# A change to a kernel

A Trainium2 kernel in Tile. Each change is traced through the code before it is run; then its result is given, and at the end why.

## The reference

~~~python
import numpy as np
def setup_inputs():
    batch, seq, dim, out_dim = 16, 1024, 512, 768
    return {
        "x": np.random.randn(batch, seq, dim).astype(np.float32),
        "gamma": np.ones(dim, dtype=np.float32),
        "weight": np.random.randn(dim, out_dim).astype(np.float32) * 0.1,
        "eps": np.float32(1e-5),
    }
def reference(x: np.ndarray, gamma: np.ndarray, weight: np.ndarray,
              eps: float) -> np.ndarray:
    rms = np.sqrt(np.mean(x ** 2, axis=-1, keepdims=True) + eps)
    x_norm = x / rms * gamma
    return np.matmul(x_norm, weight).astype(np.float32)
import numpy as _np_drawn
_drawn = setup_inputs
def setup_inputs():
    _np_drawn.random.seed(186132697)
    return _drawn()
~~~

## The kernel

This version passes the check below.

~~~python
from contextlib import ExitStack
import concourse.bass as bass
import concourse.tile as tile
from concourse import bass_utils, mybir
from concourse._compat import with_exitstack
from concourse.masks import make_identity
from concourse import _compat as _cc
_cc.warn_once_per_call_stack = lambda *a, **k: None
if hasattr(_cc, "log"):
    _cc.log.warn_once_per_call_stack = lambda *a, **k: None
F32 = mybir.dt.float32
BF16 = mybir.dt.bfloat16
AF = mybir.ActivationFunctionType
@with_exitstack
def kernel_body(
    ctx: ExitStack,
    tc: tile.TileContext,
    x: bass.AP,
    gamma: bass.AP,
    weight: bass.AP,
    eps: float,
    out: bass.AP,
):
    nc = tc.nc
    P = 128
    x = x.flatten_outer_dims()
    out = out.flatten_outer_dims()
    N, D = x.shape
    _, O = out.shape
    K = D // P
    NT = N // P
    NP = NT // 2
    XG, OG = 16, 8
    AHEAD = 20
    WIDE = 512
    def stretches(group, parts):
        first, size, i = {}, {}, 0
        for g in range(NT // group):
            for n in parts.get(g, [group]):
                for t in range(i, i + n):
                    first[t], size[t] = i, n
                i += n
        return first, size
    last = NT // OG - 1
    x_first, x_size = stretches(XG, {0: [2, 2, 4, 8], **{g: [8, 8] for g in (1, 4, 5, 6, 7)}})
    o_first, o_size = stretches(OG, {0: [2, 2, 4], 1: [4, 4], last: [4, 4]})
    def rows(ap, i, n):
        base, t = (x_first[i], x_size[i]) if i < XG else (i - i % XG, XG)
        return ap[base * P:(base + t) * P, :].rearrange("(p t) d -> p t d", t=t)[:, i - base:i - base + n, :]
    singles = ctx.enter_context(tc.tile_pool(name="singles", bufs=1))
    xin = ctx.enter_context(tc.tile_pool(name="xin", bufs=2))
    xbp = ctx.enter_context(tc.tile_pool(name="xb", bufs=4))
    junk = ctx.enter_context(tc.tile_pool(name="junk", bufs=2))
    stats = ctx.enter_context(tc.tile_pool(name="stats", bufs=4))
    xt_pool = ctx.enter_context(tc.tile_pool(name="xt", bufs=4))
    quad_in = ctx.enter_context(tc.tile_pool(name="quad_in", bufs=2))
    quad_out = ctx.enter_context(tc.tile_pool(name="quad_out", bufs=2))
    tpsum = ctx.enter_context(tc.tile_pool(name="tpsum", bufs=2, space=bass.MemoryType.PSUM))
    opsum = ctx.enter_context(tc.tile_pool(name="opsum", bufs=3, space=bass.MemoryType.PSUM))
    outp = ctx.enter_context(tc.tile_pool(name="out", bufs=3))
    x_tiles, xb_tiles, tp_tiles, rstd_of, xT_tiles, o_tiles, norm_sums = {}, {}, {}, {}, {}, {}, {}
    def held(tiles, group, i, n=1):
        return tiles[i // group][:, i % group:i % group + n, :]
    def load(i):
        if i // XG not in x_tiles:
            x_tiles[i // XG] = xin.tile([P, XG, D], F32, name="xt")
        nc.sync.dma_start(out=held(x_tiles, XG, i, x_size[i]), in_=rows(x, i, x_size[i]))
    starts = [i for i in range(NT) if x_first[i] == i]
    def load_until(i):
        while starts and starts[0] < i:
            load(starts.pop(0))
    def cast(i, engine, n=1):
        if i // 2 not in xb_tiles:
            xb_tiles[i // 2] = xbp.tile([P, 2, D], BF16, name="xb")
        engine.tensor_copy(out=xb_tiles[i // 2][:, i % 2:i % 2 + n, :], in_=held(x_tiles, XG, i, n))
    def square(i, ssq):
        jk = junk.tile([P, D], BF16, name="jk")
        nc.scalar.activation(out=jk, in_=held(x_tiles, XG, i)[:, 0, :], func=AF.Square, accum_out=ssq)
    def root(i, n, ssq):
        rms = stats.tile([P, 4], F32, name="rms")
        nc.scalar.activation(out=rms[:, :n], in_=ssq[:, :n], func=AF.Sqrt, scale=1.0 / D, bias=eps_sb)
        rstd = stats.tile([P, 4], F32, name="rstd")
        nc.vector.reciprocal(out=rstd[:, :n], in_=rms[:, :n])
        for t in range(n):
            rstd_of[i + t] = rstd[:, t:t + 1]
    def norms(i, n):
        ssq = stats.tile([P, 4], F32, name="ssq")
        for t in range(n):
            square(i + t, ssq[:, t:t + 1])
        root(i, n, ssq)
    def norms_by_four(j):
        if j % 2:
            norm_sums[j] = stats.tile([P, 4], F32, name="ssq")
        ssq = norm_sums[j - (j + 1) % 2]
        for t in range(2):
            square(2 * j + t, ssq[:, 2 * (1 - j % 2) + t:2 * (1 - j % 2) + t + 1])
        if j % 2 == 0:
            root(2 * j - 2, 4, ssq)
        elif j == NP - 1:
            root(2 * j, 2, ssq)
    def transpose_word(j, t, h):
        if j not in tp_tiles:
            tp_tiles[j] = tpsum.tile([P, 2, 2, P], F32, name="tp")
        words = xb_tiles[j].rearrange("p a d -> p (a d)").bitcast(F32)
        lo = t * (D // 2) + h * P
        nc.tensor.transpose(out=tp_tiles[j][:, t, h, :], in_=words[:, lo:lo + P], identity=ident_f)
    def evac(j, t=0, n=2):
        if j not in xT_tiles:
            xT_tiles[j] = xt_pool.tile([P, 2, 2, P, 2], BF16, name="xT")
        src = tp_tiles.pop(j).rearrange("p t h m -> p t (h m)").bitcast(BF16)
        dst = xT_tiles[j].rearrange("p t h m c -> p t (h m c)")
        nc.vector.tensor_copy(out=dst[:, t:t + n, :], in_=src[:, t:t + n, :])
    def transpose_tile(i):
        for h in range(2):
            transpose_word(i // 2, i % 2, h)
        evac(i // 2, i % 2, 1)
    B = 32
    quads, quad_moves = {}, []
    def quad_of(j):
        return j // 2 if (2 * j) % XG >= XG - 4 and 2 * j >= XG else None
    def cast_quad(q):
        quads[q] = quad_in.tile([P, 4, D], BF16, name="xq")
        nc.gpsimd.tensor_copy(out=quads[q], in_=held(x_tiles, XG, 4 * q, 4))
        turned = quad_out.tile([P, 4, 2, P, 2], BF16, name="xTq")
        for n in range(2):
            xT_tiles[2 * q + n] = turned[:, 2 * n:2 * n + 2]
        words = quads.pop(q).rearrange("p t d -> p (t d)").bitcast(F32).rearrange("p (a w) -> p a w", w=P)
        out_words = turned.rearrange("p t h m c -> p (t h m c)").bitcast(F32).rearrange("p (a m) -> p a m", m=P)
        for tokens in range(0, P, B):
            for features in range(0, P, B):
                quad_moves.append((out_words[features:features + B, :, tokens:tokens + B],
                                   words[tokens:tokens + B, :, features:features + B]))
    def move_quad(n):
        for _ in range(min(n, len(quad_moves))):
            dst, src = quad_moves.pop(0)
            nc.vector.transpose(out=dst, in_=src)
    def scale(engine, dst, src, r):
        if engine is nc.scalar:
            nc.scalar.mul(out=dst, in_=src, mul=r)
        else:
            nc.vector.tensor_single_scalar(out=dst, in_=src, scalar=r, op=mybir.AluOpType.mult)
    def accumulator():
        return opsum.tile([P, 2, WIDE], F32, name="ops").rearrange("p a b -> p (a b)")
    def out_tile(i):
        if i // OG not in o_tiles:
            o_tiles[i // OG] = outp.tile([P, OG, O], F32, name="ot")
        return o_tiles[i // OG][:, i % OG, :]
    def store(i):
        first, n = o_first[i], o_size[i]
        if i == first + n - 1:
            nc.sync.dma_start(out=rows(out, first, n), in_=held(o_tiles, OG, first, n))
    def matmul(i, k, acc, lo, hi):
        nc.tensor.matmul(out=acc[:, lo:hi], lhsT=xT_tiles[i // 2][:, i % 2, k // 2, :, k % 2], rhs=w_bf[:, k, lo:hi],
                         start=(k == 0), stop=(k == K - 1))
    def matmuls(i, acc, ks, feed=None):
        for k in ks:
            matmul(i, k, acc, 0, WIDE)
            if feed:
                feed()
            matmul(i, k, acc, WIDE, O)
    def finish_tile(i, acc, engine):
        scale(engine, out_tile(i), acc[:, :O], rstd_of[i])
        store(i)
    def feeder(pairs, gaps, alone=False):
        queue = [(j, t, h) for j in pairs for t in range(2) for h in range(2)]
        calls = iter(gaps)
        def feed():
            for _ in range(next(calls)):
                j, t, h = queue.pop(0)
                transpose_word(j, t, h)
                if alone and h == 1:
                    evac(j, t, 1)
                elif (t, h) == (1, 1):
                    evac(j)
        return feed
    with tc.manual_schedule():
        g_row = singles.tile([2, P, 2], F32)
        nc.scalar.dma_start(out=g_row, in_=gamma.rearrange("(h w c) -> h w c", w=P, c=2))
        nc.scalar.preload_act_table(AF.Sqrt)
        wv = weight.rearrange("(h w c) o -> w h (c o)", w=P, c=2)
        w_f32 = singles.tile([P, K, O], F32)
        def load_weights(h):
            nc.sync.dma_start(out=w_f32[:, 2 * h:2 * h + 2, :].rearrange("p c o -> p (c o)"), in_=wv[:, h, :])
        load_until(2)
        load_weights(0)
        load_weights(1)
        load_until(2 * XG)
        for _ in range(20):
            nc.sync.drain()
        warm = singles.tile([P, WIDE], BF16)
        nc.vector.memset(warm, 0.0)
        eps_sb = singles.tile([P, 1], F32)
        nc.vector.memset(eps_sb, float(eps))
        ident_f = singles.tile([P, P], F32)
        make_identity(nc, ident_f)
        spare = accumulator()
        def warm_up(n):
            for _ in range(n):
                nc.tensor.matmul(out=spare[:, :WIDE], lhsT=warm[:, :P], rhs=warm, start=True, stop=True)
        w_bf = singles.tile([P, K, O], BF16)
        def weights(k, engine, lo=0, hi=O):
            scale(engine, w_bf[:, k, lo:hi], w_f32[:, k, lo:hi], g_sb[:, k % 2, k // 2:k // 2 + 1])
        warm_up(6)
        gp = tpsum.tile([P, 2, 2], F32, name="tp")
        for c in range(2):
            nc.tensor.transpose(out=gp[:, c, :], in_=g_row[:, :, c], identity=ident_f[:2, :2])
        g_sb = singles.tile([P, 2, 2], F32)
        nc.vector.tensor_copy(out=g_sb, in_=gp)
        cast(0, nc.gpsimd)
        cast(1, nc.gpsimd)
        cast(2, nc.gpsimd, 2)
        norms(0, 2)
        warm_up(4)
        transpose_tile(0)
        transpose_tile(1)
        warm_up(2)
        weights(0, nc.vector, 0, WIDE)
        weights(0, nc.vector, WIDE, O)
        weights(1, nc.scalar)
        acc = [accumulator() for _ in range(2)]
        for i in range(2):
            matmuls(i, acc[i], [0, 1])
        weights(2, nc.vector)
        weights(3, nc.scalar)
        norms(2, 2)
        cast(4, nc.gpsimd)
        cast(5, nc.gpsimd)
        matmuls(0, acc[0], [2, 3])
        finish_tile(0, acc[0], nc.scalar)
        matmuls(1, acc[1], [2, 3], feeder([1], [2, 2], alone=True))
        finish_tile(1, acc[1], nc.vector)
        cast(6, nc.gpsimd, 2)
        mid, one, two, both = ([0, 0, 1, 1, 0, 1, 1, 0], [1, 1, 0, 1, 1, 0, 0, 0], [1, 0, 1, 0, 1, 0, 1, 0],
                               [1, 1, 1, 1, 1, 1, 1, 1])
        for j in range(1, NP):
            load_until((2 * j + AHEAD + XG - 1) // XG * XG)
            if j + 3 < NP and quad_of(j + 3) is None:
                cast(2 * j + 6, nc.gpsimd, 2)
            if (2 * j + 2) % XG == 0 and 2 * j + 2 < NT:
                cast_quad((2 * j + 2 + XG - 4) // 4)
            elif 2 * j >= XG:
                move_quad(3)
            if j < 4:
                norms(2 * j + 2, 2)
            if 3 <= j < NP - 2:
                norms_by_four(j + 2)
            if j < 3:
                feed = feeder([j + 1], mid if j == 1 else one, alone=j == 1)
            elif j == 3:
                feed = feeder([4, 5], both)
            elif j + 2 < NP and quad_of(j + 2) is None:
                feed = feeder([j + 2], two)
            else:
                feed = None
            for i, engine in ((2 * j, nc.scalar), (2 * j + 1, nc.vector)):
                a = accumulator()
                matmuls(i, a, range(K), feed)
                finish_tile(i, a, engine)
_INS = ['x', 'gamma', 'weight', 'eps']
_OUTS = [((16, 1024, 768), 'float32')]
_NUMBERS = {'eps': 9.999999747378752e-06}
def kernel(**inputs):
    import numpy as _np
    import concourse.bacc as _bacc
    import concourse.tile as _tile
    from concourse import mybir as _mybir
    from concourse.bass_utils import run_bass_kernel_spmd as _run
    nc = _bacc.Bacc("TRN2", target_bir_lowering=False, num_devices=1)
    arrays, args = {}, []
    for name in _INS:
        if name in _NUMBERS:
            args.append(_NUMBERS[name])
            continue
        a = _np.ascontiguousarray(inputs[name])
        if a.dtype.kind in "iu":
            a = a.astype(_np.int64)
        arrays[f"in_{name}_dram"] = a
        args.append(nc.dram_tensor(f"in_{name}_dram", a.shape, _mybir.dt.from_np(a.dtype), kind="ExternalInput").ap())
    for i, (shape, dtype) in enumerate(_OUTS):
        dt = _mybir.dt.from_np(_np.dtype(dtype))
        args.append(nc.dram_tensor(f"out_{i}_dram", shape, dt, kind="ExternalOutput").ap())
    with _tile.TileContext(nc) as tc:
        kernel_body(tc, *args)
    r = _run(nc, [arrays], core_ids=[0])
    got = tuple(r.results[0][f"out_{i}_dram"] for i in range(len(_OUTS)))
    return got[0]
~~~

## The check

Each version is built for the chip and then run in the instruction-level simulator with its race detector on. The run must end, and the outputs must be finite and agree with the reference within bounds. A version can fail by a data race, a semaphore race, a deadlock, NaN or inf, wrong values, a read of memory that it has not written, or a refusal by the build. The simulator fills memory that was never written with NaN and refuses most reads of bytes that still belong to an earlier tile. Tile gives a tile its slot at its first write; tiles of one tag take their slots in the order in which the code first writes them, while other ready work may be reordered; a deadlock over slots is found when the kernel is built.

## Change 1, to the kernel above

~~~diff
--- before.py
+++ after.py
@@ -61,10 +61,27 @@
     x_tiles, xb_tiles, tp_tiles, rstd_of, xT_tiles, o_tiles, norm_sums = {}, {}, {}, {}, {}, {}, {}
     def held(tiles, group, i, n=1):
         return tiles[i // group][:, i % group:i % group + n, :]
+    SPLIT, EXTRA = 79, NT
+    STAY, MOVED = [(0, 80), (96, 112)], [((80, 96), (0, 16)), ((112, 128), (64, 80))]
+    def load_split():
+        nc.gpsimd.memset(held(x_tiles, XG, SPLIT)[64:], 0.0)
+        for lo, hi in STAY:
+            nc.sync.dma_start(out=held(x_tiles, XG, SPLIT)[lo:hi], in_=rows(x, SPLIT, 1)[lo:hi])
+        for (lo, hi), (a, b) in MOVED:
+            nc.sync.dma_start(out=held(x_tiles, XG, EXTRA)[a:b], in_=rows(x, SPLIT, 1)[lo:hi])
+    def store_split():
+        for lo, hi in STAY:
+            nc.sync.dma_start(out=rows(out, SPLIT, 1)[lo:hi], in_=held(o_tiles, OG, SPLIT)[lo:hi])
+    def store_moved():
+        for (lo, hi), (a, b) in MOVED:
+            nc.sync.dma_start(out=rows(out, SPLIT, 1)[lo:hi], in_=held(o_tiles, OG, EXTRA)[a:b])
     def load(i):
         if i // XG not in x_tiles:
             x_tiles[i // XG] = xin.tile([P, XG, D], F32, name="xt")
-        nc.sync.dma_start(out=held(x_tiles, XG, i, x_size[i]), in_=rows(x, i, x_size[i]))
+        n = x_size[i] - (i <= SPLIT < i + x_size[i])
+        nc.sync.dma_start(out=held(x_tiles, XG, i, n), in_=rows(x, i, n))
+        if n < x_size[i]:
+            load_split()
     starts = [i for i in range(NT) if x_first[i] == i]
     def load_until(i):
         while starts and starts[0] < i:
@@ -146,9 +163,15 @@
             o_tiles[i // OG] = outp.tile([P, OG, O], F32, name="ot")
         return o_tiles[i // OG][:, i % OG, :]
     def store(i):
+        if i == EXTRA:
+            store_moved()
+            return
         first, n = o_first[i], o_size[i]
         if i == first + n - 1:
+            n -= i == SPLIT
             nc.sync.dma_start(out=rows(out, first, n), in_=held(o_tiles, OG, first, n))
+            if i == SPLIT:
+                store_split()
     def matmul(i, k, acc, lo, hi):
         nc.tensor.matmul(out=acc[:, lo:hi], lhsT=xT_tiles[i // 2][:, i % 2, k // 2, :, k % 2], rhs=w_bf[:, k, lo:hi],
                          start=(k == 0), stop=(k == K - 1))
@@ -198,6 +221,9 @@
             for _ in range(n):
                 nc.tensor.matmul(out=spare[:, :WIDE], lhsT=warm[:, :P], rhs=warm, start=True, stop=True)
         w_bf = singles.tile([P, K, O], BF16)
+        x_tiles[EXTRA // XG] = singles.tile([P, 1, D], F32, name="xt_moved")
+        nc.gpsimd.memset(x_tiles[EXTRA // XG], 0.0)
+        o_tiles[EXTRA // OG] = singles.tile([P, 1, O], F32, name="ot_moved")
         def weights(k, engine, lo=0, hi=O):
             scale(engine, w_bf[:, k, lo:hi], w_f32[:, k, lo:hi], g_sb[:, k % 2, k // 2:k // 2 + 1])
         warm_up(6)
@@ -256,6 +282,15 @@
                 a = accumulator()
                 matmuls(i, a, range(K), feed)
                 finish_tile(i, a, engine)
+            if 2 * j + 1 == SPLIT - 4:
+                cast(EXTRA, nc.gpsimd)
+                norms(EXTRA, 1)
+            elif 2 * j + 1 == SPLIT - 2:
+                transpose_tile(EXTRA)
+            elif 2 * j + 1 == SPLIT:
+                a = accumulator()
+                matmuls(EXTRA, a, range(K))
+                finish_tile(EXTRA, a, nc.scalar)
 _INS = ['x', 'gamma', 'weight', 'eps']
 _OUTS = [((16, 1024, 768), 'float32')]
 _NUMBERS = {'eps': 9.999999747378752e-06}
~~~

### Trace

**Step 1. The hunks in order.**
- Hunk 1: `SPLIT = 79`, `EXTRA = 128`. `load_split` memsets partitions 64..127 of tile 79 in pool `xin`, tag `xt`. It loads partitions 0..79 and 96..111 there and moves rows 80..95 and 112..127 to partitions 0..15 and 64..79 of `xt_moved`. The two store helpers mirror this. `load` shortens one stretch.
- Hunk 2: `store` gets an `EXTRA` branch and shortens the stretch ending at 79.
- Hunk 3: two new tiles in `singles`, `xt_moved` [128,1,512] and `ot_moved` [128,1,768], both F32, with a GpSimd memset of the first.
- Hunk 4: j=37 casts and norms tile 128 (tags `xb`, `ssq`, `jk`, `rms`, `rstd`). j=38 transposes it (`tp`, `xT`). j=39 multiplies it (`ops`) and stores.

**Step 2. Coverage.** NT=128, NP=64. Group 4 has stretches [8,8], starting at 64 and 72. For i=72, `72 <= 79 < 80` gives n=7, tiles 72..78. For i=64, n stays 8. `rows(x, 79, 1)` has base 64, t=16, column 15, shape [128,1,512]. The output stretch 72..79 stores n=7, `store_split` covers 0..79 and 96..111, and `store_moved` covers 80..95 and 112..127. The union is 0..127, each row once. Keys 128//16=8, 128//8=16 and 128//2=64 lie beyond the loop's keys (7, 15, 63).

**Step 3. First write before first read.** `load_until((2*j+35)//16*16)` first reaches 80 at j=23, which pops 64 and 72. `x_tiles[8]` and its memset were traced before the loop. Are all partitions of tile 79 written? The memset covers 64..127, and the DMAs cover 0..79 and 96..111. Nothing is left over. The memset overlaps the DMAs on 64..79 and 96..111. These are accesses to one pool tile, traced memset first, so Tile draws the write-after-write waits. `xt_moved` is fully zeroed, then loaded. A zero row gives ssq 0, rms sqrt(eps), rstd about 316, product 0: finite.

**Step 4. Legality.** The memset is GpSimd on SBUF, start partition 64, 64 partitions. The DMA slices take partitions from dim 0, 16 or 80 of them, with contiguous rows and no cast, on `nc.sync`. `ot_moved` is written by ScalarE from PSUM with a [128,1] F32 scalar, `rstd[:, 0:1]`. `transpose_tile(128)` writes `tp[:,0,h,:]` in F32, and `evac(64,0,1)` reads only half t=0, which was written. `matmul` reads `xT_tiles[64][:,0,...]`, also written. No operand breaks a rule of its engine.

**Step 5. SBUF space, bytes per partition.**
- xin 65536, out 73728, xb 8192, junk 2048, xt 8192, quad_in 8192, quad_out 8192: 174080.
- w_f32 12288, w_bf 6144, g_row 1024, warm 1024, ident 512: 20992.
- Small tiles padded to 32 B: stats 12×32=384, eps and g_sb 64.
- Old total 195520, plus 2048+3072 gives 200640.

The Trainium skill, SBUF — State Buffer, gives about 208 KiB usable, which leaves about 12,200 spare. PSUM gains no tag.

**Step 6. The memset on the GpSimd queue.** Group 4's `xt` needs group 2's slot (bufs=2). Group 2's last readers are `cast_quad(11)` at j=15, the cast of pair 21 at j=18, and the squares of 46, 47 in `norms_by_four(23)` at j=21. All precede j=23, so the slot frees. The next GpSimd instruction is `cast_quad(15)` at j=23, delayed but in no cycle.

**Step 7. Tag `xb`, 4 slots.** Pair p is cast at j=p−3 and transposed at j=p−2. Pairs 38, 39 are quad pairs (76%16=12, 78%16=14). Pair 40 is cast at j=37, then EXTRA, 41 at j=38, 42 at j=39. EXTRA is read at the end of j=38. At most 40, EXTRA and 41 are live: three of four.

**Step 8. Tags `ssq`, `rms`, `rstd`, 4 slots each.** At j=37 `norms_by_four(39)` opens an `ssq` closed at j=38. EXTRA's `ssq` is a second live tile. For `rstd`, j=36 calls `root(74,4)` (tiles 74..77, read at j=37, 38), then EXTRA, then j=38 `root(78,4)`, then j=40 `root(82,4)`. Three are live at the end of j=38. Each scale finds its `rstd`.

**Step 9. Tag `xT`, 4 slots.** Pair p is evacuated at j=p−2 and released after the matmuls of j=p. At j=36 and 37 `feed` is None. Writes: 36 (j=34), 37 (j=35), 40 (j=38), EXTRA (end of j=38), 41 (j=39), 42 (j=40), 43 (j=41), 44 and 45 are next (j=42, 43). During j=39 the live tiles are 40, EXTRA, 41. EXTRA is released at the end of j=39. During j=40 they are 40, 41, 42. Is a fifth ever needed? No, the peak is three. `tp` is popped by `evac(40)` before `transpose_tile(128)` opens one, and two slots suffice.

**Step 10. The quad moves.** The split touches tile 79, inside quad 19. `cast_quad((2*j+2+12)//4)` with j=31 gives (76)//4=19, reading tiles 76..79 after the j=23 load. `move_quad(3)` over j=32..37 issues the 16 moves before pair 38 is multiplied at j=38 (five trips give 15, j=37 gives the last). The new VectorE work at j=37 is one reciprocal and at j=38 one PSUM copy, each with a single tensor input.

**Step 11. Tag `ops` and the output.** At j=39 three accumulators are opened in turn, each released by its scale. The third takes a slot whose scale is already traced. Its first matmul per bank has `start=True` (k=0, columns 0..511 and 512..767), so stale written-bits are cleared.

**Step 12. DRAM writes.** Do the three stores at j=39 overlap? DRAM row = 8192 + 16p + column. The n=7 store writes columns 8..14, `store_split` column 15 for p in 0..79 and 96..111, `store_moved` column 15 for the rest. The rows are disjoint, so no order between them is needed. Token mapping: `xt_moved` partition a holds row lo+(a−a0), the matmul keeps token a on output partition a, and `store_moved` uses the same pairs (80..95 from 0..15, 112..127 from 64..79).

**Step 13. Weighing.** No certain fault was found. The riskiest new access is the read of tile 79's partitions 80..95 and 112..127 by `cast_quad(19)` and `square(79)`, closed by `nc.gpsimd.memset(held(x_tiles, XG, SPLIT)[64:], 0.0)`. The next risk is the overlap of that memset with the DMAs, ordered by Tile's tracking of the tile. Slots, space and coverage all hold, so the version is expected to pass.

Verdict before the run: it passes the check (chance of passing: 85 in 100).

### Result

The version passed the check. It also gave the right result on a Trainium2 chip.

## Why change 1 passed

A near version read memory that it had not written, or went out of bounds:

~~~text
RuntimeError: Attempt to read data for sbuf tensor xt_1050 (id: 167) accessed memory that's potentially conflicting with
  - xt_468 (line 79, id: 77)
~~~

From that version to this one:

~~~diff
--- before.py
+++ after.py
@@ -65,4 +65,5 @@
     STAY, MOVED = [(0, 80), (96, 112)], [((80, 96), (0, 16)), ((112, 128), (64, 80))]
     def load_split():
+        nc.gpsimd.memset(held(x_tiles, XG, SPLIT)[64:], 0.0)
         for lo, hi in STAY:
             nc.sync.dma_start(out=held(x_tiles, XG, SPLIT)[lo:hi], in_=rows(x, SPLIT, 1)[lo:hi])
~~~

The weak place is column 15 of group 4's `xt` tile. The shortened load writes tiles 72..78, and the `STAY` DMAs write tile 79 only on partitions 0..79 and 96..111. Yet `cast_quad(19)` at j=31 and the `square` of tile 79 at j=37 read all 128 partitions.

`nc.gpsimd.memset(held(x_tiles, XG, SPLIT)[64:], 0.0)` writes 64..127 first, so the gaps 80..95 and 112..127 belong to the new tile. The zero rows stay finite through `eps_sb`, and `store_split` does not store them.

The deciding rule comes from the check and the message: the simulator refuses most reads of bytes that still belong to an earlier tile. The near version lacks only this memset. With `xin` at `bufs=2`, the 32 unwritten partitions still held the slot's previous tenant. So `xt_1050` is likely group 4's tile and `xt_468` likely group 2's. The message names no instruction; the reader is likely `cast_quad(19)`, the earlier of the two in the code.

Before the change the same reads were covered by the full 8-tile load at 72. On a chip the near version would likely compute on stale `x` rows that are never stored (not run). The version with the memset gave the right result on the chip.

The trace in hindsight. Step 3 decided it; step 13 named the access and the memset whose removal breaks the near version.

Step 6 is false in "The next GpSimd instruction is `cast_quad(15)`": at j=23 `quad_of(26)` is None (52%16=4), so the cast of tiles 52, 53 comes first. Step 8 is false in "Three are live at the end of j=38": three are live during that trip, two at its end, once tile 77 is scaled. Neither alters the finding.

Step 5 guessed the 32 B padding. Step 3 assumed Tile orders the memset before the overlapping DMAs under `tc.manual_schedule()`. The build settles the space and slots, the race detector found no unordered pair, and the chip run gave the right result.

To carry over. When a change replaces a full load into a recycled pool tile with DMAs over some partition ranges, list the partitions left out and check that a line writes them in the new tile before any instruction reads all 128, even where those rows are never stored.
